# A change to a kernel

A Trainium2 kernel in Tile for eight cores. Each change is traced through the code before it is run; then its result is given, and at the end why.

## The inputs

From the reference program:

~~~python
D_MODEL = 1024
BATCH = 1
SEQ = 512
DEPTH = 1
LRU_HEADS = 8
LRU_BLOCK = D_MODEL // 8
D_LRU = LRU_HEADS * LRU_BLOCK
CONV_GROUPS = 4
D_CONV = CONV_GROUPS * (D_MODEL // 8)
D_MIX = D_LRU + D_CONV
D_IN = 2 * D_LRU + 3 * D_CONV
IN_SPLITS = (D_LRU, 2 * D_LRU, 2 * D_LRU + D_CONV, 2 * D_LRU + 2 * D_CONV)
LRU_CONV_W = 4
LRU_PADS = ((LRU_CONV_W - 1, 0), (0, LRU_CONV_W - 1))
LRU_C = 8.0
SHORT_CONV_W = 3
PEER_HEADS = 8
PEER_QDIM = 256
PEER_HALF = PEER_QDIM // 2
N_KEYS = 128
N_EXPERTS = N_KEYS * N_KEYS
PEER_TOPK = 16
PEER_CHUNK = 128
LN_EPS = 1e-5
RMS_EPS = 1e-6
ALPHA = (2.0 * DEPTH) ** 0.25
BETA = (8.0 * DEPTH) ** -0.25
kernel_name = "hymba_griffin_shortconv_peer_encoder_block"
_drawn_inputs = setup_float32
def setup_float32(seed: int = 0) -> dict:
    key = jax.random.key(0)
    ks = jax.random.split(key, 28)
    f32 = jnp.float32
    L = DEPTH
    def nrm(k, shape, scale):
        return jax.random.normal(k, shape, f32) * scale
    a0 = jax.random.uniform(ks[10], (L, 2, D_LRU), f32, minval=0.9, maxval=0.999)
    p = a0 ** (1.0 / LRU_C)
    lam = jnp.log(p) - jnp.log1p(-p)
    return {
        "x": nrm(ks[0], (BATCH, SEQ, D_MODEL), 1.0),
        "ln_emb_g": 1.0 + nrm(ks[1], (D_MODEL,), 0.02),
        "ln_emb_b": nrm(ks[2], (D_MODEL,), 0.02),
        "w_in": nrm(ks[3], (L, D_MODEL, D_IN), D_MODEL ** -0.5),
        "lru_conv_w": nrm(ks[4], (L, 2, LRU_CONV_W, D_LRU), LRU_CONV_W ** -0.5),
        "lru_conv_b": nrm(ks[5], (L, 2, D_LRU), 0.01),
        "lru_wa": nrm(ks[6], (L, 2, LRU_HEADS, LRU_BLOCK, LRU_BLOCK), LRU_BLOCK ** -0.5),
        "lru_ba": nrm(ks[7], (L, 2, D_LRU), 0.01),
        "lru_wx": nrm(ks[8], (L, 2, LRU_HEADS, LRU_BLOCK, LRU_BLOCK), LRU_BLOCK ** -0.5),
        "lru_bx": nrm(ks[9], (L, 2, D_LRU), 0.01),
        "lru_lambda": lam,
        "conv_w": nrm(ks[11], (L, SHORT_CONV_W, D_CONV), SHORT_CONV_W ** -0.5),
        "norm_lru_g": 1.0 + nrm(ks[12], (L, D_LRU), 0.02),
        "norm_conv_g": 1.0 + nrm(ks[13], (L, D_CONV), 0.02),
        "w_out": nrm(ks[14], (L, D_MIX, D_MODEL), BETA * D_MIX ** -0.5),
        "ln1_g": 1.0 + nrm(ks[15], (L, D_MODEL), 0.02),
        "ln1_b": nrm(ks[16], (L, D_MODEL), 0.02),
        "peer_wq": nrm(ks[17], (L, D_MODEL, PEER_HEADS * PEER_QDIM), D_MODEL ** -0.5),
        "peer_k1": nrm(ks[18], (L, N_KEYS, PEER_HALF), PEER_HALF ** -0.5),
        "peer_k2": nrm(ks[19], (L, N_KEYS, PEER_HALF), PEER_HALF ** -0.5),
        "peer_u": nrm(ks[20], (L, N_EXPERTS, D_MODEL), D_MODEL ** -0.5),
        "peer_v": nrm(ks[21], (L, N_EXPERTS, D_MODEL), BETA),
        "ln2_g": 1.0 + nrm(ks[22], (L, D_MODEL), 0.02),
        "ln2_b": nrm(ks[23], (L, D_MODEL), 0.02),
    }
def setup_float32(seed=0):
    import zlib
    import numpy as np
    out = dict(_drawn_inputs(seed))
    spreads = {}
    factors = {'lru_ba': 20.279, 'lru_bx': 6.741, 'norm_conv_g': 2.694, 'ln2_g': 7.967, 'ln2_b': 8.217}
    for name, (base, spread) in spreads.items():
        noise = np.random.default_rng([zlib.crc32(name.encode()), seed]).standard_normal(out[name].shape)
        drawn = base * np.exp(spread * noise) if base else spread * noise
        out[name] = __import__('jax').numpy.asarray(drawn.astype(out[name].dtype))
    for name, factor in factors.items():
        out[name] = (out[name] * factor).astype(out[name].dtype)
    return out
def setup_inputs():
    return {k: jnp.asarray(v).astype(jnp.bfloat16) for k, v in setup_float32(0).items()}
~~~

## The kernel

This version passes the check below.

~~~python
from contextlib import ExitStack
import concourse.bass as bass
import concourse.tile as tile
from concourse import mybir
from concourse.masks import make_identity
AF = mybir.ActivationFunctionType
ALU = mybir.AluOpType
AX = mybir.AxisListType
F32 = mybir.dt.float32
BF = mybir.dt.bfloat16
I32 = mybir.dt.int32
FH = mybir.dt.float16
U32 = mybir.dt.uint32
ALPHA = 2.0 ** 0.25
GROUPS = [list(range(8))]
C8 = ("core_a", "core_b", "hbm")
NEG = -3.0e38
def input_shard_spec():
    return {
        "lru_wa": (None, None, C8, None, None),
        "lru_wx": (None, None, C8, None, None),
        "lru_conv_w": (None, None, None, C8),
        "lru_conv_b": (None, None, C8),
        "lru_ba": (None, None, C8),
        "lru_bx": (None, None, C8),
        "lru_lambda": (None, None, C8),
        "conv_w": (None, None, C8),
        "norm_lru_g": (None, C8),
        "norm_conv_g": (None, C8),
        "peer_u": (None, C8, None),
        "peer_v": (None, C8, None),
    }
def kernel(tc, ins, outs):
    nc = tc.nc
    out = outs[0]
    V, A, P, T = nc.vector, nc.scalar, nc.gpsimd, nc.tensor
    pid = nc.sync.partition_id()
    D = nc.sync.dma_start
    es = ExitStack()
    es.enter_context(tc.manual_schedule())
    P0 = es.enter_context(tc.sbuf_pool(name="p0", bufs=1))
    PS = es.enter_context(tc.psum_pool(name="ps", bufs=2))
    def mm(name):
        return PS.tile([128, 512], F32, name=name, tag="mm", bufs=4)
    def sm(name):
        return PS.tile([128, 512], F32, name=name, tag="sm", bufs=2)
    def tp(name, dt=BF):
        return PS.tile([128, 1024], dt, name=name, tag="tp", bufs=2)
    identf = P0.tile([128, 128], F32, name="identf")
    identb = P0.tile([128, 128], BF, name="identb")
    onesf = P0.tile([128, 128], F32, name="onesf")
    onesb = P0.tile([128, 1], BF, name="onesb")
    identh = P0.tile([128, 128], FH, name="identh")
    sel64 = P0.tile([128, 64], BF, name="sel64")
    f64 = P0.tile([128, 64], F32, name="f64")
    f32_ = P0.tile([128, 32], F32, name="f32")
    f16 = P0.tile([128, 16], F32, name="f16")
    pair2 = P0.tile([128, 2, 64], F32, name="pair2")
    pair4 = P0.tile([128, 4, 32], F32, name="pair4")
    sel32 = P0.tile([128, 32], BF, name="sel32")
    iotaI = P0.tile([128, 128], I32, name="iotaI")
    iota16 = P0.tile([128, 16], BF, name="iota16")
    hmask = P0.tile([128, 2], BF, name="hmask")
    yr = P0.tile([128, 8, 64], FH, name="yr")
    ycr = P0.tile([64, 8, 64], FH, name="ycr")
    str_ = P0.tile([128, 8, 2], F32, name="str")
    H1T = P0.tile([128, 8, 8, 64], FH, name="H1T")
    UT = P0.tile([128, 16, 8, 128], BF, name="UT")
    h1 = P0.tile([128, 512], F32, name="h1")
    hT = P0.tile([128, 8, 64], FH, name="hT")
    h1c = P0.tile([128, 4, 256], F32, name="h1c")
    g2 = P0.tile([128, 256], BF, name="g2")
    b2 = P0.tile([128, 256], BF, name="b2")
    kk = P0.tile([128, 2, 128], BF, name="kk")
    kT = P0.tile([128, 2, 128], BF, name="kT")
    rq = es.enter_context(tc.sbuf_pool(name="wqp", bufs=1, side="right"))
    wq = rq.tile([128, 8, 2048], BF, name="wq")
    wqf = wq[:].rearrange("p a c -> p (a c)")
    rs = ExitStack()
    W = rs.enter_context(tc.sbuf_pool(name="wp", bufs=1, side="right"))
    g1 = W.tile([128, 512], BF, name="g1")
    b1 = W.tile([128, 512], BF, name="b1")
    wol = W.tile([128, 8, 1024], BF, name="wol")
    woc = W.tile([64, 8, 1024], BF, name="woc")
    hres = W.tile([128, 512], F32, name="hres")
    e1 = ExitStack()
    E = e1.enter_context(tc.sbuf_pool(name="early", bufs=1))
    make_identity(nc, identf[:])
    V.tensor_copy(identb[:], identf[:])
    zt = P0.tile([128, 512], BF, name="zt")
    V.memset(zt[:], 0.0)
    VG = E.tile([16, 128], BF, name="VG")
    VR = E.tile([21, 128], BF, name="VR")
    xt = E.tile([128, 4, 1024], BF, name="xt")
    win = E.tile([128, 8, 448], BF, name="win")
    wiv = ins["w_in"][0].rearrange("(a p) c -> p a c", p=128)
    def x_load(i):
        D(out=xt[:, i, :], in_=ins["x"][0, i * 128:(i + 1) * 128, :])
    V.memset(VR[:], 0.0)
    vrl = [
        (VR[0:8, :], ins["lru_conv_w"][0].rearrange("d k c -> (d k) c")),
        (VR[8:10, :], ins["lru_conv_b"][0]),
        (VR[14:16, :], ins["lru_lambda"][0]),
        (VR[10:12, :], ins["lru_ba"][0]),
        (VR[12:14, :], ins["lru_bx"][0]),
        (VR[16:17, :], ins["norm_lru_g"][:, :]),
        (VR[17:20, 0:64], ins["conv_w"][0]),
        (VR[20:21, 0:64], ins["norm_conv_g"][:, :]),
    ]
    for o, i_ in vrl:
        nc.gpsimd.dma_start(out=o, in_=i_)
    D(out=VG[0:8, :], in_=ins["ln_emb_g"][:].rearrange("(r c) -> r c", r=8))
    x_load(0)
    D(out=VG[8:16, :], in_=ins["ln_emb_b"][:].rearrange("(r c) -> r c", r=8))
    for i in range(1, 4):
        x_load(i)
    D(out=win[:, :, 0:128], in_=wiv[:, :, bass.ds(pid * 128, 128)])
    wa = E.tile([128, 2, 128], BF, name="wa")
    wx = E.tile([128, 2, 128], BF, name="wx")
    D(out=wa[:], in_=ins["lru_wa"][0].rearrange("d h i j -> i (d h) j"))
    for n, off in enumerate((2560, 3072)):
        D(out=win[:, :, 256 + n * 64:320 + n * 64], in_=wiv[:, :, bass.ds(pid * 64 + off, 64)])
    D(out=wx[:], in_=ins["lru_wx"][0].rearrange("d h i j -> i (d h) j"))
    D(out=win[:, :, 128:256], in_=wiv[:, :, bass.ds(pid * 128 + 1024, 128)])
    D(out=win[:, :, 384:448], in_=wiv[:, :, bass.ds(pid * 64 + 2048, 64)])
    def bcast(t, ap, q):
        n = 1024 // q
        D(out=t[:], in_=ap.rearrange("(q c) -> q c", q=q).unsqueeze(1).to_broadcast([q, 128 // q, n]))
    un = [UT[:, j].rearrange("p a b -> p (a b)") for j in range(16)]
    def u_load(j):
        D(out=un[j], in_=ins["peer_u"][0, j * 128:(j + 1) * 128, :])
    def u_tile(j, eng):
        ps = tp("ups")
        for dt in range(8):
            T.transpose(ps[:, dt * 128:(dt + 1) * 128], un[j][:, dt * 128:(dt + 1) * 128], identb[:])
        src = ps[:].rearrange("p (a b) -> p a b", a=8)
        if eng is A:
            A.copy(UT[:, j, :, :], src)
        else:
            V.tensor_copy(UT[:, j, :, :], src)
    xo = E.tile([128, 512], BF, name="xo")
    g0 = E.tile([128, 512], BF, name="g0")
    b0 = E.tile([128, 512], BF, name="b0")
    for n in range(2):
        D(out=xo[n * 64:(n + 1) * 64, :], in_=ins["x"][0, bass.ds(pid * 64, 64), n * 512:(n + 1) * 512])
    bcast(g0, ins["ln_emb_g"][:], 2)
    bcast(b0, ins["ln_emb_b"][:], 2)
    for j in range(4):
        u_load(j)
    D(out=kk[:, 0, :], in_=ins["peer_k1"][0])
    D(out=kk[:, 1, :], in_=ins["peer_k2"][0])
    D(out=woc[:], in_=ins["w_out"][0, 1024:1536, :].rearrange("(r p) d -> p r d", p=64))
    for n in range(2):
        D(out=wol[:, n * 4:(n + 1) * 4, :],
          in_=ins["w_out"][0, n * 512:(n + 1) * 512, :].rearrange("(r p) d -> p r d", p=128))
    wqv = ins["peer_wq"][0].rearrange("(a p) c -> p a c", p=128)
    def q_cols(t, dt, n):
        return t[:, dt, :].rearrange("p (g n c) -> p g n c", g=2, n=2)[:, :, n, :]
    def q_load(dt, n):
        D(out=q_cols(wq[:], dt, n), in_=q_cols(wqv, dt, n))
    V.memset(onesf[:], 1.0)
    V.memset(onesb[:], 1.0)
    P.iota(iotaI[:], [[1, 128]], base=0, channel_multiplier=0)
    P.iota(iota16[:], [[1, 16]], base=0, channel_multiplier=0, allow_small_or_imprecise_dtypes=True)
    P.memset(h1c[:], 0.0)
    eps = P0.tile([128, 2], F32, name="eps")
    V.memset(eps[:, 0:1], 1e-5)
    V.memset(eps[:, 1:2], 1e-6)
    warm = P0.tile([128, 2], F32, name="warm")
    V.memset(warm[:], 1.0)
    A.activation(warm[:, 0:1], warm[:, 1:2], AF.Sqrt)
    V.tensor_tensor(f64[:], identf[:, 0:64], identf[:, 64:128], ALU.add)
    V.tensor_tensor(f32_[:], f64[:, 0:32], f64[:, 32:64], ALU.add)
    V.tensor_tensor(f16[:], f32_[:, 0:16], f32_[:, 16:32], ALU.add)
    V.tensor_copy(sel64[:], f64[:])
    V.tensor_copy(identh[:], identf[:])
    V.memset(sel32[:], 0.0)
    V.tensor_copy(sel32[:, 0:16], f16[:])
    V.tensor_scalar(pair2[:], f64[:].unsqueeze(1).to_broadcast([128, 2, 64]), 0.5, None, ALU.mult)
    V.tensor_scalar(pair4[:], f32_[:].unsqueeze(1).to_broadcast([128, 4, 32]), 0.25, None, ALU.mult)
    V.memset(hmask[:], 0.0)
    V.memset(hmask[0:64, 0:1], 1.0)
    V.memset(hmask[64:128, 1:2], 1.0)
    def ln_moments(pool, src, name):
        st = pool.tile([128, 6], F32, name=name + "s")
        V.bn_stats(st[:], src)
        m = pool.tile([128, 2], F32, name=name + "m")
        V.bn_aggr(m[:], st[:])
        V.scalar_tensor_tensor(m[:, 1:2], m[:, 0:1], m[:, 0:1], m[:, 1:2], ALU.mult, ALU.add)
        return m
    def ln_var(pool, m, pair, name):
        ps = sm(name + "p")
        T.matmul(ps[:, 0:2], pair[:].rearrange("p a b -> p (a b)"), m[:], start=True, stop=True)
        r = pool.tile([128, 4], F32, name=name + "r")
        V.tensor_copy(r[:, 0:2], ps[:, 0:2])
        V.scalar_tensor_tensor(r[:, 2:3], r[:, 0:1], r[:, 0:1], r[:, 1:2], ALU.mult, ALU.subtract)
        A.activation(r[:, 2:3], r[:, 2:3], AF.Sqrt, scale=-1.0, bias=eps[:, 0:1])
        return r
    def ln_rstd(r):
        V.reciprocal(r[:, 3:4], r[:, 2:3])
        return r[:, 0:1], r[:, 3:4]
    def ln_finish(pool, m, pair, name):
        return ln_rstd(ln_var(pool, m, pair, name))
    def ln_stats(pool, src, pair, name):
        return ln_finish(pool, ln_moments(pool, src, name), pair, name)
    def busy(n):
        ps = sm("busy")
        for _ in range(n):
            T.matmul(ps[:], identb[:], zt[:], start=True, stop=True)
    ones2 = E.tile([5, 128], BF, name="ones2")
    V.memset(ones2[:], 0.0)
    V.memset(ones2[0:2, :], 1.0)
    GB = E.tile([128, 8, 5], BF, name="GB")
    gb16 = E.tile([128, 8], BF, name="gb16")
    V.memset(GB[:], 0.0)
    wg = E.tile([128, 8, 448], BF, name="wg")
    def wscale(c0, n):
        P.tensor_tensor(wg[:, :, c0:c0 + n], win[:, :, c0:c0 + n],
                        gb16[:].unsqueeze(2).to_broadcast([128, 8, n]), ALU.mult)
    mv = E.tile([128, 4, 2], F32, name="mv")
    xT = E.tile([128, 8, 512], BF, name="xT")
    busy(5)
    for i in range(4):
        ps = tp("xps")
        for dt in range(8):
            T.transpose(ps[:, dt * 128:(dt + 1) * 128], xt[:, i, dt * 128:(dt + 1) * 128], identb[:])
        A.copy(xT[:, :, i * 128:(i + 1) * 128], ps[:].rearrange("p (a b) -> p a b", a=8))
        st = E.tile([128, 2, 6], F32, name="st", bufs=2)
        for s in range(2):
            V.bn_stats(st[:, s, :], xt[:, i, s * 512:(s + 1) * 512])
        V.bn_aggr(mv[:, i, :], st[:])
        if i == 0:
            vps = PS.tile([128, 1024], BF, name="vps", tag="sm", bufs=2)
            T.transpose(vps[:, 0:16], VG[:], identb[0:16, 0:16])
            V.tensor_scalar(GB[:, :, 2], vps[:, 0:8], -1.0, None, ALU.mult)
            V.tensor_scalar(GB[:, :, 3], vps[:, 0:8], -1.0, None, ALU.mult)
            V.tensor_copy(GB[:, :, 4], vps[:, 8:16])
            V.tensor_copy(gb16[:], vps[:, 0:8])
        if i == 1:
            busy(1)
    wscale(0, 128)
    wscale(256, 128)
    vps2 = PS.tile([128, 1024], BF, name="vps2", tag="sm", bufs=2)
    T.transpose(vps2[:, 0:21], VR[:], identb[0:21, 0:21])
    std = E.tile([128, 4], F32, name="std")
    A.activation(std[:], mv[:, :, 1], AF.Sqrt, bias=eps[:, 0:1])
    VC = E.tile([128, 21], F32, name="VC")
    hb = E.tile([128, 4], F32, name="hb")
    dw = E.tile([128, 8, 128], BF, name="dw")
    dwc = E.tile([64, 3, 64], BF, name="dwc")
    def col(i, n=128):
        return VC[0:n, i:i + 1]
    def dwk(k0, k1):
        for k in range(k0, k1):
            V.tensor_scalar(dw[:, k, :], identb[:], col(k), None, ALU.mult)
    st5 = E.tile([128, 4, 5], BF, name="st5")
    V.tensor_copy(VC[:], vps2[:, 0:21])
    V.tensor_copy(st5[:, :, 2], mv[:, :, 0])
    V.tensor_tensor(st5[:, :, 3], mv[:, :, 0], st5[:, :, 2], ALU.subtract)
    rstd = E.tile([128, 4], F32, name="rstd")
    V.reciprocal(rstd[:], std[:])
    V.tensor_copy(st5[:, :, 0], rstd[:])
    V.tensor_copy(st5[:, :, 4], std[:])
    V.tensor_tensor(st5[:, :, 1], rstd[:], st5[:, :, 0], ALU.subtract)
    dwk(0, 2)
    CB = E.tile([5, 448], BF, name="CB")
    rowsb = E.tile([5, 512], BF, name="rowsb")
    Rb = E.tile([128, 512], F32, name="Rb")
    def cproj(c0, n):
        ps = sm("cps")
        for dt in range(8):
            T.matmul(ps[0:5, 0:n], GB[:, dt, :], win[:, dt, c0:c0 + n], start=dt == 0, stop=dt == 7)
        return ps
    def cstore(ps, c0, n):
        A.copy(CB[:, c0:c0 + n], ps[0:5, 0:n])
    def zmore(ps, c0, n, d0, d1=8):
        for dt in range(d0, d1):
            T.matmul(ps[0:n, :], wg[:, dt, c0:c0 + n], xT[:, dt, :], start=dt == 0, stop=False)
    def zbegin(c0, n, name, d1=8):
        ps = mm(name)
        zmore(ps, c0, n, 0, d1)
        return ps
    def zend(ps, c0, n):
        T.matmul(ps[0:n, :], CB[:, c0:c0 + n], rowsb[:], start=False, stop=True)
        return ps
    cstore(cproj(0, 128), 0, 128)
    cps = cproj(256, 128)
    zx = zbegin(0, 128, "zx", 5)
    rps = tp("rps")
    for i in range(4):
        T.transpose(rps[0:5, i * 128:(i + 1) * 128], st5[:, i, :], identb[:])
    zmore(zx, 0, 128, 5)
    V.tensor_copy(rowsb[:], rps[0:5, 0:512])
    cstore(cps, 256, 128)
    spl = E.tile([128, 2], F32, name="spl")
    A.activation(spl[:], VC[:, 14:16], AF.Softplus, scale=-1.0)
    c4 = E.tile([128, 2], F32, name="c4")
    Rps = mm("Rps")
    T.matmul(Rps[:], ones2[:], rowsb[:], start=True, stop=True)
    zend(zx, 0, 128)
    A.copy(Rb[:], Rps[:])
    cpg = cproj(128, 128)
    cpb = cproj(384, 64)
    A.activation(warm[:, 0:1], warm[:, 1:2], AF.Exp)
    dwk(2, 4)
    V.tensor_scalar(hb[:], VC[:, 10:14], 0.5, None, ALU.mult)
    col1 = tc.collective(replica_groups=GROUPS, shared_outs=[yr[:], ycr[:], str_[:], H1T[:]], sems=4)
    cc = col1.__enter__()
    sy, sc_, sst, sh = cc.sems
    xrp = E.tile([128, 518], FH, name="xrp")
    P.memset(xrp[:, 0:3], 0.0)
    P.memset(xrp[:, 515:518], 0.0)
    V.tensor_tensor(xrp[:, 3:515], zx[:], Rb[:], ALU.mult)
    dwk(4, 8)
    V.tensor_copy(CB[:, 128:256], cpg[0:5, 0:128])
    V.tensor_copy(CB[:, 384:448], cpb[0:5, 0:64])
    V.tensor_scalar(c4[:], spl[:], -4.0, None, ALU.mult)
    R2 = E.tile([64, 512], F32, name="R2")
    wscale(128, 128)
    wscale(384, 64)
    P.tensor_tensor(R2[:], Rb[0:64, :], Rb[0:64, :], ALU.mult)
    for k in range(3):
        P.tensor_scalar(dwc[:, k, :], identb[0:64, 0:64], col(17 + k, 64), None, ALU.mult)
    pp = E.tile([64, 514], FH, name="pp")[:]
    P.memset(pp[:, 0:1], 0.0)
    P.memset(pp[:, 513:514], 0.0)
    xc = E.tile([128, 2, 512], FH, name="xc")
    pcv = []
    for d in range(2):
        ps = mm("cv")
        for k in range(4):
            o = k + 3 * d
            T.matmul(ps[:], dw[:, d * 4 + k, :], xrp[:, o:o + 512], start=k == 0, stop=k == 3)
        pcv.append(ps)
    A.activation(xc[:, 0, :], pcv[0][:], AF.Identity, bias=col(8))
    V.tensor_scalar(xc[:, 1, :], pcv[1][:], col(9), None, ALU.add)
    xtf = xt[:].rearrange("p a b -> p (a b)")
    th = xtf[:, 0:2048].bitcast(F32).rearrange("p (k t) -> p k t", k=2)
    uu = xtf[:, 2048:3072].bitcast(FH).rearrange("p (k t) -> p k t", k=2)
    ah = xtf[:, 3072:4096].bitcast(FH).rearrange("p (k t) -> p k t", k=2)
    aa = E.tile([128, 2, 512], F32, name="aa")
    a2 = E.tile([128, 2, 512], F32, name="a2")
    hh = E.tile([128, 2, 512], FH, name="hh")
    cxs = E.tile([64, 512], F32, name="cxs")
    pri = []
    for w_, n in ((wa, "r"), (wx, "i")):
        for d in range(2):
            ps = mm("r" + n)
            T.matmul(ps[:], w_[:, d, :], xc[:, d, :], start=True, stop=True)
            pri.append(ps)
    for d in range(2):
        A.activation(th[:, d, :], pri[d][:], AF.Tanh, scale=0.5, bias=hb[:, d:d + 1])
        A.activation(aa[:, d, :], th[:, d, :], AF.Exp, scale=c4[:, d:d + 1], bias=c4[:, d:d + 1])
        V.scalar_tensor_tensor(a2[:, d, :], aa[:, d, :], -0.25, aa[:, d, :], ALU.mult, ALU.mult)
        V.tensor_scalar(a2[:, d, :], a2[:, d, :], 0.25, 1e-30, ALU.add, ALU.max)
    for d in range(2):
        A.activation(uu[:, d, :], pri[2 + d][:], AF.Tanh, scale=0.5, bias=hb[:, 2 + d:3 + d])
        V.scalar_tensor_tensor(uu[:, d, :], uu[:, d, :], 1.0, xc[:, d, :], ALU.add, ALU.mult)
    zcx = zend(zbegin(256, 128, "zcx"), 256, 128)
    zg_ = zend(zbegin(128, 128, "zg"), 128, 128)
    zcb = zend(zbegin(384, 64, "zcb"), 384, 64)
    zg = E.tile([128, 512], F32, name="zg")
    gl = E.tile([128, 512], FH, name="gl")
    zcs = E.tile([64, 512], F32, name="zcs")
    A.copy(cxs[:], zcx[64:128, :])
    A.activation(warm[:, 0:1], warm[:, 1:2], AF.Sqrt)
    for d in range(2):
        A.activation(ah[:, d, :], a2[:, d, :], AF.Sqrt)
    V.tensor_tensor(cxs[:], zcx[0:64, :], cxs[:], ALU.mult)
    P.tensor_tensor(pp[:, 1:513], cxs[:], R2[:], ALU.mult)
    A.copy(zg[:], zg_[:])
    P.tensor_tensor(zg[:], zg[:], Rb[:], ALU.mult)
    A.activation(warm[:, 0:1], warm[:, 1:2], AF.Gelu_apprx_tanh)
    A.activation(gl[:], zg[:], AF.Gelu_apprx_tanh)
    A.copy(zcs[:], zcb[0:64, :])
    P.tensor_tensor(zcs[:], zcs[:], Rb[0:64, :], ALU.mult)
    u_tile(0, A)
    kps = tp("kps")
    for i in range(2):
        T.transpose(kps[:, i * 128:(i + 1) * 128], kk[:, i, :], identb[:])
    A.copy(kT[:], kps[:, 0:256].rearrange("p (a b) -> p a b", a=2))
    pcc = mm("pcc")
    for k in range(3):
        T.matmul(pcc[0:64, :], dwc[:, k, :], pp[:, k:k + 512], start=k == 0, stop=k == 2)
    busy(2)
    V.tensor_tensor(uu[:, 0, :], uu[:, 0, :], ah[:, 0, :], ALU.mult)
    V.tensor_tensor_scan(hh[:, 0, :], aa[:, 0, :], uu[:, 0, :], 0.0, ALU.mult, ALU.add)
    V.tensor_tensor(uu[:, 1, :], uu[:, 1, :], ah[:, 1, :], ALU.mult)
    V.tensor_tensor_scan(hh[:, 1, ::-1], aa[:, 1, ::-1], uu[:, 1, ::-1], 0.0, ALU.mult, ALU.add)
    ycs = E.tile([64, 8, 64], FH, name="ycs")
    ycq = E.tile([64, 512], BF, name="ycq")
    yl = E.tile([128, 512], FH, name="yl")
    yc = E.tile([64, 512], FH, name="yc")
    ys = E.tile([128, 8, 64], FH, name="ys")
    ysq = E.tile([128, 512], BF, name="ysq")
    V.tensor_tensor(yl[:], hh[:, 0, :], hh[:, 1, :], ALU.add)
    V.tensor_tensor(yl[:], yl[:], gl[:], ALU.mult)
    V.tensor_scalar(ys[:].rearrange("p a b -> p (a b)"), yl[:], col(16), None, ALU.mult)
    inc_y = cc.remote_dma_broadcast_einops(yr[:], ys[:], remote_sem=sy, rearrange="R p S f -> S p R f")
    A.activation(ysq[:], yl[:], AF.Square)
    V.tensor_tensor(yc[:], pcc[0:64, :], zcs[:], ALU.mult)
    V.tensor_scalar(ycs[:].rearrange("p a b -> p (a b)"), yc[:], col(20, 64), None, ALU.mult)
    inc_c = cc.remote_dma_broadcast_einops(ycr[:], ycs[:], remote_sem=sc_, rearrange="R p S f -> S p R f")
    sps = sm("sps")
    for n in range(2):
        o = sps[n * 64:(n + 1) * 64, :]
        for j in range(8):
            T.matmul(o[:, 2 * j:2 * j + 1], ysq[:, j * 64:(j + 1) * 64], onesb[:], start=True, stop=True)
    A.activation(ycq[:], yc[:], AF.Square)
    A.activation(warm[:, 0:1], warm[:, 1:2], AF.Sqrt)
    busy(2)
    for n in range(2):
        o = sps[n * 64:(n + 1) * 64, :]
        for j in range(8):
            T.matmul(o[:, 2 * j + 1:2 * j + 2], ycq[:, j * 64:(j + 1) * 64], onesb[0:64, :], start=True, stop=True)
    sts = E.tile([128, 8, 2], F32, name="sts")
    V.tensor_copy(sts[:], sps[:, 0:16].rearrange("p (a b) -> p a b", a=8))
    inc_s = cc.remote_dma_broadcast_einops(str_[:], sts[:], remote_sem=sst, rearrange="R p S f -> S p R f")
    P.memset(un[4][:, 0:1], 0.0)
    cc.wait_inc(sy, inc_y, acquire=[yr[:]])
    cc.wait_inc(sc_, inc_c, acquire=[ycr[:]])
    cc.wait_inc(sst, inc_s, acquire=[str_[:]])
    mu0, rr0 = ln_stats(E, xo[:], pair2, "l0")
    busy(3)
    V.scalar_tensor_tensor(hres[:], xo[:], mu0, g0[:], ALU.subtract, ALU.mult)
    V.scalar_tensor_tensor(hres[:], hres[:], rr0, b0[:], ALU.mult, ALU.add)
    V.tensor_scalar(hres[:], hres[:], ALPHA, None, ALU.mult)
    e1.close()
    L = es.enter_context(tc.sbuf_pool(name="late", bufs=1, reuse_waits="tile"))
    ACTT = L.tile([128, 16, 512], BF, name="ACTT")
    Gr = L.tile([128, 4, 8, 256], BF, name="Gr")
    VV = L.tile([128, 16, 1024], BF, name="VV")
    iota = L.tile([128, 128, 16], BF, name="iota")
    bcast(g1, ins["ln1_g"][0], 2)
    bcast(b1, ins["ln1_b"][0], 2)
    for j in range(4, 6):
        u_load(j)
    for dt in range(8):
        q_load(dt, 0)
    for dt in range(8):
        q_load(dt, 1)
    pl = mm("pl")
    pc = mm("pc")
    for r in range(8):
        for n in range(2):
            T.matmul(pl[n * 64:(n + 1) * 64, :], yr[:, r, :], wol[:, r, n * 512:(n + 1) * 512], start=r == 0, stop=r == 7)
    for r in range(8):
        for n in range(2):
            T.matmul(pc[n * 64:(n + 1) * 64, :], ycr[:, r, :], woc[:, r, n * 512:(n + 1) * 512], start=r == 0, stop=r == 7)
    st2 = W.tile([128, 2], F32, name="st2")
    V.tensor_reduce(st2[:], str_[:].rearrange("p r k -> p k r"), AX.X, ALU.add)
    A.activation(st2[:, 0:1], st2[:, 0:1], AF.Sqrt, scale=1.0 / 1024, bias=eps[:, 1:2])
    A.activation(st2[:, 1:2], st2[:, 1:2], AF.Sqrt, scale=1.0 / 512, bias=eps[:, 1:2])
    rms = W.tile([128, 2], F32, name="rms")
    V.reciprocal(rms[:], st2[:])
    pre = W.tile([128, 512], F32, name="pre")
    V.scalar_tensor_tensor(pre[:], pl[:], rms[:, 0:1], hres[:], ALU.mult, ALU.add)
    V.scalar_tensor_tensor(pre[:], pc[:], rms[:, 1:2], pre[:], ALU.mult, ALU.add)
    u_tile(1, A)
    u_tile(2, A)
    r1 = ln_var(W, ln_moments(W, pre[:], "l1"), pair2, "l1")
    u_tile(3, A)
    busy(5)
    mu, rr = ln_rstd(r1)
    V.scalar_tensor_tensor(h1[:], pre[:], mu, g1[:], ALU.subtract, ALU.mult)
    hi = W.tile([128, 512], FH, name="hi")
    V.scalar_tensor_tensor(hi[:], h1[:], rr, b1[:], ALU.mult, ALU.add)
    V.scalar_tensor_tensor(h1[:], h1[:], rr, b1[:], ALU.mult, ALU.add)
    ps = tp("hps", FH)
    for k in range(4):
        T.transpose(ps[:, k * 128:(k + 1) * 128], hi[:, k * 128:(k + 1) * 128], identh[:])
    A.copy(hT[:].rearrange("p (n k) t -> p k n t", n=2),
           ps[:, 0:512].rearrange("p (k n t) -> p k n t", k=4, n=2))
    inc = cc.remote_dma_broadcast_einops(H1T[:], hT[:], remote_sem=sh, repeat="R p a b -> S p R a b")
    P.memset(un[6][:, 0:1], 0.0)
    cc.wait_inc(sh, inc, acquire=[H1T[:]])
    col1.__exit__(None, None, None)
    P.iota(iota[:], [[1, 128], [0, 16]], base=0, channel_multiplier=0, allow_small_or_imprecise_dtypes=True)
    def v_load(q):
        D(out=VV[:, q * 2:(q + 1) * 2, :],
          in_=ins["peer_v"][0, q * 256:(q + 1) * 256, :].rearrange("(a p) d -> p a d", p=128))
    for j in range(6, 16):
        u_load(j)
    for q in range(8):
        v_load(q)
    for q in range(4):
        for ch in range(4):
            o = (q // 2) * 64 + ch * 16
            D(out=h1c[q * 32:q * 32 + 16, ch, :], in_=h1[o:o + 16, (q % 2) * 256:(q % 2) * 256 + 256])
    bcast(g2, ins["ln2_g"][0], 4)
    bcast(b2, ins["ln2_b"][0], 4)
    rs.close()
    M = es.enter_context(tc.sbuf_pool(name="mid", bufs=1, side="right", reuse_waits="tile"))
    Yr = M.tile([128, 4, 1024], BF, name="Yr")
    FIN = M.tile([128, 4, 8, 256], BF, name="FIN")
    qh = M.tile([128, 1024], FH, name="qh")
    S = M.tile([128, 8, 128], F32, name="S")
    vv = M.tile([128, 8, 16], F32, name="vv")
    ii = M.tile([128, 8, 16], I32, name="ii")
    i_f = M.tile([128, 8, 16], BF, name="i_f")
    cd = M.tile([128, 4, 112], F32, name="cd")
    tv = M.tile([128, 4, 16], F32, name="tv")
    def q_part(qp, b):
        h4, hf = b // 2, b % 2
        for hg in range(2):
            o = ((b % 4) * 2 + hg) * 64
            c = (hg * 4 + h4) * 256 + hf * 128
            for dt in range(8):
                T.matmul(qp[:, o:o + 64], wq[:, dt, c:c + 128], hT[:, dt, :], start=dt == 0, stop=dt == 7)
    def q_out(qp, n):
        A.copy(qh[:, n * 512:(n + 1) * 512], qp[:])
    def scores(n):
        ps = mm("sc")
        for b in range(4):
            o = (n * 4 + b) * 128
            T.matmul(ps[:, b * 128:(b + 1) * 128], qh[:, o:o + 128], kT[:, b % 2, :], start=True, stop=True)
        V.scalar_tensor_tensor(S[:, n * 4:(n + 1) * 4, :].bitcast(I32),
                               ps[:].rearrange("p (a b) -> p a b", a=4).bitcast(I32), -128,
                               iotaI[:].unsqueeze(1).to_broadcast([128, 4, 128]), ALU.bitwise_and, ALU.bitwise_or)
    def topk1(n):
        for b in range(n * 4, n * 4 + 4):
            V.max(vv[:, b, 0:8], S[:, b, :])
            V.match_replace(S[:, b, :], vv[:, b, 0:8], S[:, b, :], NEG)
            V.max(vv[:, b, 8:16], S[:, b, :])
    def topk2(n):
        hs = slice(n * 2, n * 2 + 2)
        v1, v2 = vv[:, n * 4:n * 4 + 4:2, :], vv[:, n * 4 + 1:n * 4 + 4:2, :]
        V.tensor_tensor(cd[:, hs, 0:64].rearrange("p h (a b) -> p h a b", a=4),
                        v1[:, :, 0:4].unsqueeze(3).to_broadcast([128, 2, 4, 16]),
                        v2.unsqueeze(2).to_broadcast([128, 2, 4, 16]), ALU.add)
        V.tensor_tensor(cd[:, hs, 64:112].rearrange("p h (a b) -> p h a b", a=12),
                        v1[:, :, 4:16].unsqueeze(3).to_broadcast([128, 2, 12, 4]),
                        v2[:, :, 0:4].unsqueeze(2).to_broadcast([128, 2, 12, 4]), ALU.add)
        V.scalar_tensor_tensor(cd[:, hs, :].bitcast(I32), cd[:, hs, :].bitcast(I32), -128,
                               iotaI[:, 0:112].unsqueeze(1).to_broadcast([128, 2, 112]),
                               ALU.bitwise_and, ALU.bitwise_or)
        for h in range(n * 2, n * 2 + 2):
            V.max(tv[:, h, 0:8], cd[:, h, :])
            V.match_replace(cd[:, h, :], tv[:, h, 0:8], cd[:, h, :], NEG)
            V.max(tv[:, h, 8:16], cd[:, h, :])
    q0 = mm("q0")
    for b in range(4):
        q_part(q0, b)
    q_out(q0, 0)
    A.activation(warm[:, 0:1], warm[:, 1:2], AF.Gelu)
    col2 = tc.collective(replica_groups=GROUPS, shared_outs=[Gr[:], Yr[:], FIN[:]], sems=12)
    cc = col2.__enter__()
    sems = cc.sems
    def act(j, parts=()):
        ps = mm("ac")
        for dt in range(8):
            T.matmul(ps[:].rearrange("p (r t) -> p r t", r=8), UT[:, j, dt, :], H1T[:, :, dt, :],
                     start=dt == 0, stop=dt == 7)
            if dt % 4 == 3 and len(parts) > dt // 4:
                parts[dt // 4]()
        A.activation(ACTT[:, j, :], ps[:], AF.Gelu)
    u_tile(4, A)
    q1 = mm("q1")
    for b in range(4, 8):
        q_part(q1, b)
    q_out(q1, 1)
    scores(0)
    topk1(0)
    topk2(0)
    u_tile(5, A)
    act(0)
    scores(1)
    topk1(1)
    topk2(1)
    for j in range(1, 4):
        act(j)
    u_tile(6, A)
    act(4)
    u_tile(7, A)
    act(5)
    for j in range(8, 10):
        u_tile(j, A)
    act(6)
    V.tensor_scalar(ii[:], vv[:].bitcast(I32), 127, None, ALU.bitwise_and)
    V.tensor_copy(i_f[:], ii[:])
    val = M.tile([128, 3, 64], BF, name="val")
    ex = M.tile([128, 4, 16], F32, name="ex")
    V.tensor_tensor(ex[:], tv[:], tv[:, :, 0:1].to_broadcast([128, 4, 16]), ALU.subtract)
    A.activation(ex[:], ex[:], AF.Exp)
    pos_ = M.tile([128, 64], I32, name="pos")
    pos = pos_[:]
    V.tensor_scalar(pos, tv[:].rearrange("p h k -> p (h k)").bitcast(I32), 127, None, ALU.bitwise_and)
    s4 = M.tile([128, 64], I32, name="s4")
    s2_ = M.tile([128, 64], I32, name="s2")
    am = M.tile([128, 64], BF, name="am")
    bm = M.tile([128, 64], I32, name="bm")
    bmf = M.tile([128, 64], BF, name="bmf")
    V.tensor_scalar(s4[:], pos, 4, None, ALU.arith_shift_right)
    V.tensor_scalar(s2_[:], pos, 2, None, ALU.arith_shift_right)
    V.scalar_tensor_tensor(am[:], s2_[:], -12.0, s4[:], ALU.add, ALU.max)
    V.tensor_scalar(bm[:], pos, 64.0, 12.0, ALU.is_lt, ALU.mult)
    V.scalar_tensor_tensor(bm[:], bm[:], 3, pos, ALU.bitwise_or, ALU.bitwise_and)
    V.tensor_copy(bmf[:], bm[:])
    for w, (src, off) in enumerate(((am, 0), (bmf, 1))):
        eq = S[:].rearrange("p b k -> p (b k)").bitcast(BF)[:, w * 1024:w * 1024 + 1024].rearrange(
            "p (h k a) -> p h k a", h=4, k=16)
        V.tensor_tensor(eq, src[:].rearrange("p (h k) -> p h k", h=4).unsqueeze(3).to_broadcast([128, 4, 16, 16]),
                        iota16[:].unsqueeze(1).unsqueeze(1).to_broadcast([128, 4, 16, 16]), ALU.is_equal)
        V.tensor_tensor(eq, eq, i_f[:, off::2, :].unsqueeze(2).to_broadcast([128, 4, 16, 16]), ALU.mult)
        with nc.allow_low_precision(reason="sum with a single nonzero term, an integer below 128"):
            V.tensor_reduce(val[:, w, :].rearrange("p (h k) -> p h k", h=4), eq, AX.X, ALU.add)
    zz = M.tile([128, 4], F32, name="zz")
    V.tensor_reduce(zz[:], ex[:], AX.X, ALU.add)
    V.reciprocal(zz[:], zz[:])
    V.tensor_tensor(val[:, 2, :].rearrange("p (h k) -> p h k", h=4), ex[:],
                    zz[:].unsqueeze(2).to_broadcast([128, 4, 16]), ALU.mult)
    pad = M.tile([128, 3, 2, 64], BF, name="pad")
    V.tensor_tensor(pad[:], val[:].unsqueeze(2).to_broadcast([128, 3, 2, 64]),
                    hmask[:].unsqueeze(1).unsqueeze(3).to_broadcast([128, 3, 2, 64]), ALU.mult)
    for j in range(7, 10):
        u_tile(j + 3, A)
        act(j)
    for j in range(13, 16):
        u_tile(j, A)
    ips = sm("ips")
    for q in range(3):
        T.matmul(ips[:, q * 64:(q + 1) * 64], pad[:, q, :, :].rearrange("p a b -> p (a b)"), sel64[:], start=True, stop=True)
    ID = M.tile([128, 3, 64], BF, name="ID")
    V.tensor_copy(ID[:], ips[:, 0:192].rearrange("p (a b) -> p a b", a=3))
    def wqv_(o):
        return wqf[:, o * 2048:(o + 1) * 2048]
    onehot = {}
    def hot(ch):
        o1 = wqv_(ch % 2).rearrange("p (i t) -> p i t", t=16)
        o2 = wqv_(2 + ch % 2).rearrange("p (i t) -> p i t", t=16)
        ts = slice(ch * 16, (ch + 1) * 16)
        def bc(q):
            return ID[:, q, ts].unsqueeze(1).to_broadcast([128, 128, 16])
        V.tensor_tensor(o1, iota[:], bc(0), ALU.is_equal)
        V.tensor_tensor(o2, iota[:], bc(1), ALU.is_equal)
        V.tensor_tensor(o1, o1, bc(2), ALU.mult)
        onehot[ch] = (o1, o2)
    def gate_part(ch, t4):
        def run():
            o1, o2 = onehot[ch]
            gs = wqv_(4 + ch % 2).rearrange("p (c i t) -> p c i t", c=8, i=16)
            ps = sm("gp")
            for t in range(4):
                tt = t4 * 4 + t
                T.matmul(ps[:, t * 128:(t + 1) * 128], o2[:, :, tt], o1[:, :, tt], start=True, stop=True)
            A.copy(gs[:, :, :, t4 * 4:t4 * 4 + 4].rearrange("p c i t -> p t (c i)"),
                   ps[:].rearrange("p (t c) -> p t c", t=4))
        return run
    def gsend(ch):
        gs = wqv_(4 + ch % 2).rearrange("p (c f) -> p c f", c=8)
        return cc.remote_dma_broadcast_einops(Gr[:, ch, :, :], gs, remote_sem=sems[ch], rearrange="R p S f -> S p R f")
    def gwait(ch, inc):
        cc.wait_inc(sems[ch], inc, acquire=[Gr[:, ch, :, :]])
    gas = {}
    def gact(ch, half):
        if half == 0:
            gas[ch] = wqv_(6 + ch % 2).rearrange("p (j r t) -> p j r t", j=16, r=8)
        js = slice(half * 8, half * 8 + 8)
        V.tensor_tensor(gas[ch][:, js], Gr[:, ch, :, :].rearrange("p r (j t) -> p j r t", j=16)[:, js],
                        ACTT[:].rearrange("p j (r t) -> p j r t", r=8)[:, js, :, ch * 16:(ch + 1) * 16], ALU.mult)
    hot(0)
    hot(1)
    act(10, [gate_part(0, 0), gate_part(0, 1)])
    act(11, [gate_part(0, 2), gate_part(0, 3)])
    gi = [gsend(0)]
    hot(2)
    act(12, [gate_part(1, 0), gate_part(1, 1)])
    act(13, [gate_part(1, 2), gate_part(1, 3)])
    gi.append(gsend(1))
    gwait(0, gi[0])
    gact(0, 0)
    hot(3)
    act(14)
    act(15)
    gact(0, 1)
    A.activation(warm[:, 0:1], warm[:, 1:2], AF.Sqrt)
    fin_inc = {}
    def vpart(ch, py, j0, j1):
        ga = gas[ch]
        for j in range(j0, j1):
            for n in range(2):
                T.matmul(py[n][:], ga[:, j, :, :].rearrange("p r t -> p (r t)"), VV[:, j, n * 512:(n + 1) * 512],
                         start=j == 0, stop=j == 15)
    def vsend(ch, py):
        yo = wqv_(ch % 2)[:, 0:1024]
        A.copy(yo[:, 0:512], py[0][:])
        V.tensor_copy(yo[:, 512:1024], py[1][:])
        return cc.remote_dma_broadcast_einops(Yr[:, ch, :], yo, remote_sem=sems[4 + ch],
                                              rearrange="R (S p) f -> S (R p) f")
    x2t = {}
    def ln2a(ch):
        pf = sm("pf")
        for q in range(4):
            T.matmul(pf[q * 32:(q + 1) * 32, 0:256], sel32[:], Yr[:, ch, q * 256:(q + 1) * 256], start=True, stop=True)
        x2 = M.tile([128, 256], F32, name="x2", bufs=2)
        V.scalar_tensor_tensor(x2[:], h1c[:, ch, :], ALPHA, pf[:, 0:256], ALU.mult, ALU.add)
        x2t[ch] = (x2, ln_moments(M, x2[:], f"l2{ch}"))
    def ln2b(ch):
        x2, m = x2t[ch]
        mu, rr = ln_finish(M, m, pair4, f"l2{ch}")
        V.scalar_tensor_tensor(x2[:], x2[:], mu, g2[:], ALU.subtract, ALU.mult)
        fo = M.tile([128, 256], BF, name="fo", bufs=2)
        V.scalar_tensor_tensor(fo[:], x2[:], rr, b2[:], ALU.mult, ALU.add)
        fin_inc[ch] = cc.remote_dma_broadcast_einops(FIN[:, ch, :, :], fo[:], remote_sem=sems[8 + ch],
                                                     repeat="R p f -> S p R f")
    ov = out[0].rearrange("(r c t) (q d) -> c q t r d", r=8, c=4, q=4)
    def store(ch):
        cc.wait_inc(sems[8 + ch], fin_inc[ch], acquire=[FIN[:, ch, :, :]])
        for q in range(4):
            D(out=ov[ch, q], in_=FIN[q * 32:q * 32 + 16, ch, :, :])
    for ch in range(4):
        py = [mm("y0"), mm("y1")]
        if ch == 0:
            for k in range(2):
                for t4 in range(4):
                    vpart(ch, py, k * 4 + t4, k * 4 + t4 + 1)
                    gate_part(2 + k, t4)()
                gi.append(gsend(2 + k))
                gwait(1 + k, gi[1 + k])
            vpart(ch, py, 8, 10)
        else:
            vpart(ch, py, 0, 5)
        if ch > 0:
            cc.wait_inc(sems[3 + ch], yinc, acquire=[Yr[:, ch - 1, :]])
            ln2a(ch - 1)
        if ch > 0:
            vpart(ch, py, 5, 10)
            ln2b(ch - 1)
        if ch < 3:
            gact(ch + 1, 0)
            gact(ch + 1, 1)
        vpart(ch, py, 10, 16)
        if ch == 0:
            gwait(3, gi[3])
        yinc = vsend(ch, py)
        if ch > 0:
            store(ch - 1)
    cc.wait_inc(sems[7], yinc, acquire=[Yr[:, 3, :]])
    ln2a(3)
    ln2b(3)
    store(3)
    col2.__exit__(None, None, None)
    es.close()
~~~

## The check

Each version is built for the chip and then run in the instruction-level simulator with its race detector on. The run must end, and the outputs must be finite and agree with the reference within bounds. A version can fail by a data race, a semaphore race, a deadlock, NaN or inf, wrong values, a read of memory that it has not written, or a refusal by the build. The simulator fills memory that was never written with NaN and refuses most reads of bytes that still belong to an earlier tile. Tile gives a tile its slot at its first write; tiles of one tag take their slots in the order in which the code first writes them, while other ready work may be reordered; a deadlock over slots is found when the kernel is built. The race detector takes semaphore waits and drains, with what follows from them, as order. Queue order serves between TensorE's matmuls and transposes, except in the row-tile case below; on another engine it does not order a compute instruction's write after an earlier compute instruction's read, whatever the distance. It also counts as data races, when nothing orders them, two engines on one PSUM bank and 32-partition quadrant, reads included; two matmuls from different row tiles of one tiling mode into one bank and quadrant; and two Pool instructions in which different Q7 cores both read or both write the same 16 partitions, the cores being counted from each operand's start partition. A wait on an engine's compute instruction covers its earlier compute instructions. Most reads of SBUF or PSUM bytes last written under another tensor's name are refused, padding included.

## Change 1, to the kernel above

~~~diff
--- before.py
+++ after.py
@@ -90,31 +90,33 @@
     zt = P0.tile([128, 512], BF, name="zt")
     V.memset(zt[:], 0.0)
     VG = E.tile([16, 128], BF, name="VG")
-    VR = E.tile([21, 128], BF, name="VR")
+    VR = E.tile([12, 128], BF, name="VR")
+    VS = E.tile([9, 128], BF, name="VS")
     xt = E.tile([128, 4, 1024], BF, name="xt")
     win = E.tile([128, 8, 448], BF, name="win")
     wiv = ins["w_in"][0].rearrange("(a p) c -> p a c", p=128)
     def x_load(i):
         D(out=xt[:, i, :], in_=ins["x"][0, i * 128:(i + 1) * 128, :])
-    V.memset(VR[:], 0.0)
+    V.memset(VS[:], 0.0)
     vrl = [
         (VR[0:8, :], ins["lru_conv_w"][0].rearrange("d k c -> (d k) c")),
         (VR[8:10, :], ins["lru_conv_b"][0]),
-        (VR[14:16, :], ins["lru_lambda"][0]),
-        (VR[10:12, :], ins["lru_ba"][0]),
-        (VR[12:14, :], ins["lru_bx"][0]),
-        (VR[16:17, :], ins["norm_lru_g"][:, :]),
-        (VR[17:20, 0:64], ins["conv_w"][0]),
-        (VR[20:21, 0:64], ins["norm_conv_g"][:, :]),
+        (VR[10:12, :], ins["lru_lambda"][0]),
+        (VS[0:2, :], ins["lru_ba"][0]),
+        (VS[2:4, :], ins["lru_bx"][0]),
+        (VS[4:5, :], ins["norm_lru_g"][:, :]),
+        (VS[5:8, 0:64], ins["conv_w"][0]),
+        (VS[8:9, 0:64], ins["norm_conv_g"][:, :]),
     ]
     for o, i_ in vrl:
         nc.gpsimd.dma_start(out=o, in_=i_)
     D(out=VG[0:8, :], in_=ins["ln_emb_g"][:].rearrange("(r c) -> r c", r=8))
     x_load(0)
     D(out=VG[8:16, :], in_=ins["ln_emb_b"][:].rearrange("(r c) -> r c", r=8))
-    for i in range(1, 4):
-        x_load(i)
+    x_load(1)
     D(out=win[:, :, 0:128], in_=wiv[:, :, bass.ds(pid * 128, 128)])
+    x_load(2)
+    x_load(3)
     wa = E.tile([128, 2, 128], BF, name="wa")
     wx = E.tile([128, 2, 128], BF, name="wx")
     D(out=wa[:], in_=ins["lru_wa"][0].rearrange("d h i j -> i (d h) j"))
@@ -160,9 +162,6 @@
         D(out=q_cols(wq[:], dt, n), in_=q_cols(wqv, dt, n))
     V.memset(onesf[:], 1.0)
     V.memset(onesb[:], 1.0)
-    P.iota(iotaI[:], [[1, 128]], base=0, channel_multiplier=0)
-    P.iota(iota16[:], [[1, 16]], base=0, channel_multiplier=0, allow_small_or_imprecise_dtypes=True)
-    P.memset(h1c[:], 0.0)
     eps = P0.tile([128, 2], F32, name="eps")
     V.memset(eps[:, 0:1], 1e-5)
     V.memset(eps[:, 1:2], 1e-6)
@@ -191,14 +190,14 @@
     def ln_var(pool, m, pair, name):
         ps = sm(name + "p")
         T.matmul(ps[:, 0:2], pair[:].rearrange("p a b -> p (a b)"), m[:], start=True, stop=True)
-        r = pool.tile([128, 4], F32, name=name + "r")
-        V.tensor_copy(r[:, 0:2], ps[:, 0:2])
-        V.scalar_tensor_tensor(r[:, 2:3], r[:, 0:1], r[:, 0:1], r[:, 1:2], ALU.mult, ALU.subtract)
-        A.activation(r[:, 2:3], r[:, 2:3], AF.Sqrt, scale=-1.0, bias=eps[:, 0:1])
-        return r
-    def ln_rstd(r):
-        V.reciprocal(r[:, 3:4], r[:, 2:3])
-        return r[:, 0:1], r[:, 3:4]
+        r = pool.tile([128, 2], F32, name=name + "r")
+        V.tensor_scalar(r[:, 0:1], ps[:, 0:1], ps[:, 0:1], ps[:, 1:2], ALU.mult, ALU.subtract)
+        A.activation(r[:, 0:1], r[:, 0:1], AF.Sqrt, scale=-1.0, bias=eps[:, 0:1])
+        return ps[:, 0:1], r
+    def ln_rstd(mr):
+        mu, r = mr
+        V.reciprocal(r[:, 1:2], r[:, 0:1])
+        return mu, r[:, 1:2]
     def ln_finish(pool, m, pair, name):
         return ln_rstd(ln_var(pool, m, pair, name))
     def ln_stats(pool, src, pair, name):
@@ -236,12 +235,10 @@
             V.tensor_scalar(GB[:, :, 3], vps[:, 0:8], -1.0, None, ALU.mult)
             V.tensor_copy(GB[:, :, 4], vps[:, 8:16])
             V.tensor_copy(gb16[:], vps[:, 0:8])
-        if i == 1:
-            busy(1)
     wscale(0, 128)
     wscale(256, 128)
     vps2 = PS.tile([128, 1024], BF, name="vps2", tag="sm", bufs=2)
-    T.transpose(vps2[:, 0:21], VR[:], identb[0:21, 0:21])
+    T.transpose(vps2[:, 0:12], VR[:], identb[0:12, 0:12])
     std = E.tile([128, 4], F32, name="std")
     A.activation(std[:], mv[:, :, 1], AF.Sqrt, bias=eps[:, 0:1])
     VC = E.tile([128, 21], F32, name="VC")
@@ -254,7 +251,7 @@
         for k in range(k0, k1):
             V.tensor_scalar(dw[:, k, :], identb[:], col(k), None, ALU.mult)
     st5 = E.tile([128, 4, 5], BF, name="st5")
-    V.tensor_copy(VC[:], vps2[:, 0:21])
+    V.tensor_copy(VC[:, 0:12], vps2[:, 0:12])
     V.tensor_copy(st5[:, :, 2], mv[:, :, 0])
     V.tensor_tensor(st5[:, :, 3], mv[:, :, 0], st5[:, :, 2], ALU.subtract)
     rstd = E.tile([128, 4], F32, name="rstd")
@@ -293,7 +290,7 @@
     V.tensor_copy(rowsb[:], rps[0:5, 0:512])
     cstore(cps, 256, 128)
     spl = E.tile([128, 2], F32, name="spl")
-    A.activation(spl[:], VC[:, 14:16], AF.Softplus, scale=-1.0)
+    A.activation(spl[:], VC[:, 10:12], AF.Softplus, scale=-1.0)
     c4 = E.tile([128, 2], F32, name="c4")
     Rps = mm("Rps")
     T.matmul(Rps[:], ones2[:], rowsb[:], start=True, stop=True)
@@ -303,25 +300,30 @@
     cpb = cproj(384, 64)
     A.activation(warm[:, 0:1], warm[:, 1:2], AF.Exp)
     dwk(2, 4)
-    V.tensor_scalar(hb[:], VC[:, 10:14], 0.5, None, ALU.mult)
+    vps3 = PS.tile([128, 1024], BF, name="vps3", tag="sm", bufs=2)
+    T.transpose(vps3[:, 0:9], VS[:], identb[0:9, 0:9])
     col1 = tc.collective(replica_groups=GROUPS, shared_outs=[yr[:], ycr[:], str_[:], H1T[:]], sems=4)
     cc = col1.__enter__()
     sy, sc_, sst, sh = cc.sems
     xrp = E.tile([128, 518], FH, name="xrp")
+    P.iota(iotaI[:], [[1, 128]], base=0, channel_multiplier=0)
+    P.iota(iota16[:], [[1, 16]], base=0, channel_multiplier=0, allow_small_or_imprecise_dtypes=True)
     P.memset(xrp[:, 0:3], 0.0)
     P.memset(xrp[:, 515:518], 0.0)
     V.tensor_tensor(xrp[:, 3:515], zx[:], Rb[:], ALU.mult)
     dwk(4, 8)
     V.tensor_copy(CB[:, 128:256], cpg[0:5, 0:128])
     V.tensor_copy(CB[:, 384:448], cpb[0:5, 0:64])
+    V.tensor_copy(VC[:, 12:21], vps3[:, 0:9])
+    V.tensor_scalar(hb[:], VC[:, 12:16], 0.5, None, ALU.mult)
     V.tensor_scalar(c4[:], spl[:], -4.0, None, ALU.mult)
     R2 = E.tile([64, 512], F32, name="R2")
     wscale(128, 128)
     wscale(384, 64)
     P.tensor_tensor(R2[:], Rb[0:64, :], Rb[0:64, :], ALU.mult)
+    pp = E.tile([64, 514], FH, name="pp")[:]
     for k in range(3):
         P.tensor_scalar(dwc[:, k, :], identb[0:64, 0:64], col(17 + k, 64), None, ALU.mult)
-    pp = E.tile([64, 514], FH, name="pp")[:]
     P.memset(pp[:, 0:1], 0.0)
     P.memset(pp[:, 513:514], 0.0)
     xc = E.tile([128, 2, 512], FH, name="xc")
@@ -348,6 +350,7 @@
             ps = mm("r" + n)
             T.matmul(ps[:], w_[:, d, :], xc[:, d, :], start=True, stop=True)
             pri.append(ps)
+    m0 = ln_moments(E, xo[:], "l0")
     for d in range(2):
         A.activation(th[:, d, :], pri[d][:], AF.Tanh, scale=0.5, bias=hb[:, d:d + 1])
         A.activation(aa[:, d, :], th[:, d, :], AF.Exp, scale=c4[:, d:d + 1], bias=c4[:, d:d + 1])
@@ -368,6 +371,7 @@
         A.activation(ah[:, d, :], a2[:, d, :], AF.Sqrt)
     V.tensor_tensor(cxs[:], zcx[0:64, :], cxs[:], ALU.mult)
     P.tensor_tensor(pp[:, 1:513], cxs[:], R2[:], ALU.mult)
+    r0 = ln_var(E, m0, pair2, "l0")
     A.copy(zg[:], zg_[:])
     P.tensor_tensor(zg[:], zg[:], Rb[:], ALU.mult)
     A.activation(warm[:, 0:1], warm[:, 1:2], AF.Gelu_apprx_tanh)
@@ -416,11 +420,12 @@
     sts = E.tile([128, 8, 2], F32, name="sts")
     V.tensor_copy(sts[:], sps[:, 0:16].rearrange("p (a b) -> p a b", a=8))
     inc_s = cc.remote_dma_broadcast_einops(str_[:], sts[:], remote_sem=sst, rearrange="R p S f -> S p R f")
+    P.memset(h1c[:], 0.0)
     P.memset(un[4][:, 0:1], 0.0)
     cc.wait_inc(sy, inc_y, acquire=[yr[:]])
     cc.wait_inc(sc_, inc_c, acquire=[ycr[:]])
     cc.wait_inc(sst, inc_s, acquire=[str_[:]])
-    mu0, rr0 = ln_stats(E, xo[:], pair2, "l0")
+    mu0, rr0 = ln_rstd(r0)
     busy(3)
     V.scalar_tensor_tensor(hres[:], xo[:], mu0, g0[:], ALU.subtract, ALU.mult)
     V.scalar_tensor_tensor(hres[:], hres[:], rr0, b0[:], ALU.mult, ALU.add)
@@ -461,8 +466,8 @@
     r1 = ln_var(W, ln_moments(W, pre[:], "l1"), pair2, "l1")
     u_tile(3, A)
     busy(5)
+    V.scalar_tensor_tensor(h1[:], pre[:], r1[0], g1[:], ALU.subtract, ALU.mult)
     mu, rr = ln_rstd(r1)
-    V.scalar_tensor_tensor(h1[:], pre[:], mu, g1[:], ALU.subtract, ALU.mult)
     hi = W.tile([128, 512], FH, name="hi")
     V.scalar_tensor_tensor(hi[:], h1[:], rr, b1[:], ALU.mult, ALU.add)
     V.scalar_tensor_tensor(h1[:], h1[:], rr, b1[:], ALU.mult, ALU.add)
@@ -612,11 +617,10 @@
     pad = M.tile([128, 3, 2, 64], BF, name="pad")
     V.tensor_tensor(pad[:], val[:].unsqueeze(2).to_broadcast([128, 3, 2, 64]),
                     hmask[:].unsqueeze(1).unsqueeze(3).to_broadcast([128, 3, 2, 64]), ALU.mult)
-    for j in range(7, 10):
+    for j in range(7, 9):
         u_tile(j + 3, A)
         act(j)
-    for j in range(13, 16):
-        u_tile(j, A)
+    u_tile(12, A)
     ips = sm("ips")
     for q in range(3):
         T.matmul(ips[:, q * 64:(q + 1) * 64], pad[:, q, :, :].rearrange("p a b -> p (a b)"), sel64[:], start=True, stop=True)
@@ -660,6 +664,9 @@
                         ACTT[:].rearrange("p j (r t) -> p j r t", r=8)[:, js, :, ch * 16:(ch + 1) * 16], ALU.mult)
     hot(0)
     hot(1)
+    act(9)
+    for j in range(13, 16):
+        u_tile(j, A)
     act(10, [gate_part(0, 0), gate_part(0, 1)])
     act(11, [gate_part(0, 2), gate_part(0, 3)])
     gi = [gsend(0)]
~~~

### Trace

1. The diff, in order.
 - `VR` shrinks to [12,128] and a new `VS` [9,128] takes the other rows. The memset moves to `VS`, and lambda moves to VR rows 10:12.
 - `win` columns 0:128 load before x tiles 2 and 3.
 - The two iotas move into the collective, and the `h1c` memset moves after the third broadcast.
 - `ln_var` drops the PSUM copy and returns `ps[:, 0:1]` as the mean, so an "sm" tile lives longer.
 - `busy(1)` ("sm") goes. The `vps2` transpose has 12 columns, VC is filled in two parts, and `vps3` ("sm") is added after `cpb`.
 - `m0` and `r0` for `l0` are computed early. `hres` uses `ln_rstd(r0)`.
 - The `h1` statement precedes `ln_rstd(r1)`.
 - `act(9)` and `u_tile` 13..15 move after `hot(1)`.

2. Is VR fully written without a memset? The DMAs write rows 0:8, 8:10 and 10:12, each 128 wide: 8+2+2 = 12 rows. VS rows are 0:2, 2:4, 4, 5:8 and 8, nine in all; rows 5..8 get only 64 columns, and `V.memset(VS[:], 0.0)` supplies the rest. Nothing is unwritten.

3. Do the column numbers still agree? VC 0:8 are taps, 8:10 conv bias and 10:12 lambda; `Softplus` reads 10:12. From VS, VC 12:14 is ba, 14:16 bx, 16 norm_lru, 17:20 conv_w and 20 norm_conv. `hb` reads 12:16, so hb 0:2 is ba and 2:4 is bx, as the tanh biases want. `col(16)`, `col(17 + k, 64)` and `col(20, 64)` are unchanged. `V.tensor_copy(VC[:, 12:21], ...)` stands before `hb`, before the Pool `dwc` lines, and before both later uses. The identity slices 12x12 and 9x9 match the partition counts.

4. Is the new `tensor_scalar` legal? Its input and both scalars are fp32 [128,1] in one PSUM tile. The Trainium skill's PSUM page allows VectorE one PSUM tensor input and says pointer scalars do not count; both scalars share fp32. The value is mean*mean minus the second moment, so minus the variance; `scale=-1.0` plus eps gives the same std as before. All operands start at partition 0. `r` column 0 is written by V, then A, and column 1 by the reciprocal; no column is read unwritten.

5. Slots of "sm" (two) at the front: busy(5) s0, vps s1, vps2 s0, cproj(0) s1, cps s0, cpg s1, cpb s0. cps needs vps2 read by the VC copy, which precedes it. vps3 then needs cpg's slot, but cpg's reader `V.tensor_copy(CB[:, 128:256], cpg[0:5, 0:128])` comes later in the text. Is that a cycle? V before that copy does the xrp product, needing zx and Rb (both already issued), and `dwk(4, 8)`, needing VC 0:12. None of it needs vps3 or later TensorE work. TensorE waits, V copies, s1 frees, and vps3 is written. Closed even with strict order on each engine.

6. Next, l0p: it may take s0 once cpb is copied. It is held until `V.scalar_tensor_tensor(hres[:], xo[:], mu0, g0[:], ...)`, far below. Between come busy(2), sps, another busy(2), then busy(3). First busy(2): s1, with no reader. sps: s1 again, taken for its first eight columns per half.

7. The second `busy(2)` stands between the two halves of sps. s0 holds l0p and s1 holds sps. sps is released after the `sts` copy, which needs the odd columns, written on TensorE after this busy in the text. l0p is released by `hres`, after `sts` in V's text. Does this lock? With strict text order on both TensorE and V it would: busy waits for a slot, `sts` waits for the odd columns, and those stand behind busy.

8. The stated rule is that only first writes within one tag keep code order, while other ready work may be reordered. The odd-column matmuls write sps, which already has its slot, and read ycq, produced by `A.activation(ycq[:], yc[:], AF.Square)` with no "sm" dependence. They are ready and may pass the blocked busy; then `sts` is copied, s1 frees and busy goes. busy feeds nothing. The lock thus depends on whether `tc.manual_schedule()` withdraws that freedom; its definition is not printed. By the printed rule this closes, with real doubt.

9. busy(3) precedes `hres` in the text, but V's reads do not depend on it, and s1 serves it. For l1p: l0p is read before, busy(5) takes the other slot, and `h1` reads `r1[0]` and frees it. For each `ln2b`, pf is read by `x2` and l2p is read by the first STT; nothing else of "sm" splits a tile there, since the ch 0 gate parts come before ln2a(0).

10. Can TensorE collide with V's longer read of a statistics bank? Two live tiles never share a bank, and the bank is reused only after its release, so waits cover it. V's STT with a PSUM scalar orders against the l0p matmul through the same tile's dependency.

11. Moved Pool work: `iotaI` is first read in `scores`, `iota16` in the eq loop, and `h1c` by its later DMAs, on separate bytes. All of it still precedes those readers, and P0 is not recycled. Pool iota outputs and xrp memsets touch different tensors.

12. Experts: the loop runs u_tile(10), act(7), u_tile(11), act(8), then u_tile(12). After hot(1) come act(9) and u_tile 13, 14, 15. act(9) reads UT 9, turned earlier by `range(8, 10)`; act(10)..act(15) find 10..15 turned. ACTT 9 is written before `gact`. Moving past `hot` matters only to wq slices, which these lines do not touch.

13. Weighing: values, shapes and writes agree everywhere. The riskiest new access is the PSUM mean kept through the split sps with only two slots; the line that closes it is the odd-column matmul into sps, ready to pass the busy. The forecast is a pass, with a slot deadlock at build as the main alternative.

Verdict before the run: it passes the check (chance of passing: 54 in 100).

### Result

The version deadlocked.

~~~text
concourse.bass_interp.DeadlockException: Deadlock detected!
Tile busy_562 (needed by I-563, InstMatmult from kernel.py::208) is waiting for a slot of tag 'sm' of pool 'ps' (bufs=2); all of that tag's slots are held by l0p_493, sps_543.
If the tiles on a line above must be live at the same time, raise bufs= for their tag or give some of them another tag.
Core 0, ins I-564, InstMatmult from kernel.py::208 deadlocked waiting for instruction I-563, InstMatmult from kernel.py::208 to start in instruction I-564
Core 0, ins I-565, InstMatmult from kernel.py::419 deadlocked waiting for instruction I-564, InstMatmult from kernel.py::208 to start in instruction I-565
Core 0, ins I-566, InstMatmult from kernel.py::419 deadlocked waiting for instruction I-565, InstMatmult from kernel.py::419 to start in instruction I-566
Core 0, ins I-567, InstMatmult from kernel.py::419 deadlocked waiting for instruction I-565, InstMatmult from kernel.py::419 to start in instruction I-567
Core 0, ins I-569, InstMatmult from kernel.py::419 deadlocked waiting for instruction I-567, InstMatmult from kernels/tile_own_e
~~~

## Trying a fix

Step 7 found this lock: busy_562 is the second busy(2), l0p_493 comes from r0, sps_543 is sps. I-565 is an odd-column matmul, waiting for the busy matmuls. The repair must end l0p's last read earlier; centring hres beside r0 keeps the early statistics.

~~~diff
--- before.py
+++ after.py
@@ -373,4 +373,5 @@
     P.tensor_tensor(pp[:, 1:513], cxs[:], R2[:], ALU.mult)
     r0 = ln_var(E, m0, pair2, "l0")
+    V.scalar_tensor_tensor(hres[:], xo[:], r0[0], g0[:], ALU.subtract, ALU.mult)
     A.copy(zg[:], zg_[:])
     P.tensor_tensor(zg[:], zg[:], Rb[:], ALU.mult)
@@ -428,5 +429,4 @@
     mu0, rr0 = ln_rstd(r0)
     busy(3)
-    V.scalar_tensor_tensor(hres[:], xo[:], mu0, g0[:], ALU.subtract, ALU.mult)
     V.scalar_tensor_tensor(hres[:], hres[:], rr0, b0[:], ALU.mult, ALU.add)
     V.tensor_scalar(hres[:], hres[:], ALPHA, None, ALU.mult)
~~~

The moved line follows the l0p matmul and precedes every later use of V, so l0p is released without needing sps. The first busy and sps then alternate over two slots, and the second busy finds one free. The values stay the same; xo and g0 are loaded by then, and hres lies in W, open since the start. The l1 and l2 statistics split no other tile. The remaining risk is a fault that the deadlock hid, which weighs little. Chance of passing: 86 in 100.

The patched version passed the check.

The run confirms that the patch closes the slot deadlock and that no second fault lay behind it under this check; the patched version was not run on a chip. It cures the fault: l0p is read and released before `sps` needs a slot, with no added wait or slot. Ending the last read of `l0p` earlier is not the only repair, although the note before the run says that it must be done: nothing reads the second `busy(2)`, so moving it out from between the two halves of `sps` would also break the cycle, but that was not run. The early `l0` statistics stay. Given up is only the later place of the centring, which now precedes the `uu` products and scans on the Vector engine.

## Why change 1 failed

The deciding rule comes from the message: here the matmuls keep their written order on TensorE, ready or not, so a filler matmul that waits for a slot holds back everything behind it. The cycle closes on the Vector engine: the last read of `l0p`, in the first `hres` line, is written after the `sts` copy, and that copy waits for the odd-column matmuls held behind the filler. The printed part of the message ends before it reaches those two lines, but the patch moves just that `hres` line ahead and the lock is gone. The likely reason is `tc.manual_schedule()`, whose body is not printed. Before the change, `ln_stats` for `l0` ran after `sts`, and `ln_var` copied the mean into `r`, so no statistics tile was live across the two halves of `sps`.

On a chip. The build stops while the instructions are being ordered, so no program exists and nothing reaches a chip.

The trace in hindsight. Step 8 went wrong. It says the odd-column matmuls "are ready and may pass the blocked busy", taking reordering as permission for one TensorE instruction to overtake another. Step 7 had the cycle under code order. `es.enter_context(tc.manual_schedule())` is printed at the top and tells against free reordering; step 8 noticed it and still closed on the favourable reading. Step 13 relied on that closure.

Step 6's slot count is right, and step 5 had applied the strict-order test that should have decided step 8. Step 11 is wrong that `h1c` is first read by its later DMAs, on separate bytes: those DMAs write `h1c`, over bytes that the memset also wrote, and its first read is in `ln2a`. That slip had no part in the deadlock.

To carry over. When a change keeps a PSUM tile live longer under a tag with few slots, count the tag's live tiles at each later first write, including filler matmuls placed between two halves of another tile. A full tag locks only where every release that could free a slot depends on the blocked write or on work behind it. Under `tc.manual_schedule()`, walk the engines in code order and do not let ready matmuls overtake a blocked one.
